# Step order of the retention/pooling middle section, with a tidy of the norm-rounding, group-sum and interleaving helpers

A Trainium2 kernel in raw Bass, reviewed for correctness before it was run.

## The reference

~~~python
import jax, jax.numpy as jnp
from jax import lax
import numpy as np
D_MODEL = 1024
BATCH = 1
SEQ = 512
DEPTH = 2
DEC_BATCH = 1
DEC_SEQ = 32
PAST_LEN = 1024
CHUNK = 64
POOL_WINDOWS = (2, 4, 8, 16)
POOL_GROUPS = len(POOL_WINDOWS)
POOL_WIDTH = D_MODEL // 2
POOL_GD = POOL_WIDTH // POOL_GROUPS
POOL_BUF = max(POOL_WINDOWS) - 1
RET_HEADS = 4
RET_DK = D_MODEL // 8
RET_DV = D_MODEL // 8
RET_WIDTH = RET_HEADS * RET_DV
N_BRANCH = 2
IN_WIDTH = POOL_WIDTH + 4 * RET_WIDTH + N_BRANCH * D_MODEL
D_FF = ((8 * D_MODEL // 3 + 127) // 128) * 128
N_MOD = 9
ROPE_BASE = 10000.0
EPS = 1e-6
kernel_name = "hybrid_pool_retention_streaming_step"
F32 = jnp.float32
def rmsnorm(x, g):
    xf = x.astype(F32)
    r = lax.rsqrt(jnp.mean(xf * xf, axis=-1, keepdims=True) + EPS)
    return (xf * r).astype(x.dtype) * g
def swiglu(h, w_up, w_down):
    a, b = jnp.split(h @ w_up, 2, axis=-1)
    return (jax.nn.silu(a) * b) @ w_down
def rope(x, pos):
    half = x.shape[-1] // 2
    inv = ROPE_BASE ** (-jnp.arange(half, dtype=F32) / half)
    ang = pos.astype(F32)[:, None] * inv[None, :]
    cos = jnp.cos(ang)[None, :, None, :]
    sin = jnp.sin(ang)[None, :, None, :]
    x1 = x[..., :half].astype(F32)
    x2 = x[..., half:].astype(F32)
    return jnp.concatenate([x1 * cos - x2 * sin, x2 * cos + x1 * sin], axis=-1).astype(x.dtype)
def log_gammas():
    return jnp.log1p(-jnp.exp2(-5.0 - jnp.arange(RET_HEADS, dtype=F32)))
def pool_mix(u, buf, start, pool_map, pool_scale):
    B, T, P = u.shape
    L = POOL_BUF
    full = jnp.concatenate([buf.astype(u.dtype), u], axis=1)
    cs0 = jnp.pad(jnp.cumsum(full.astype(F32), axis=1), ((0, 0), (1, 0), (0, 0)))
    pos = start + jnp.arange(T)
    ys = []
    for gi, w in enumerate(POOL_WINDOWS):
        sl = slice(gi * POOL_GD, (gi + 1) * POOL_GD)
        s = cs0[:, L + 1:L + 1 + T, sl] - cs0[:, L + 1 - w:L + 1 - w + T, sl]
        cnt = jnp.minimum(w, pos + 1).astype(F32)
        ys.append((s / cnt[None, :, None]).astype(u.dtype) - u[..., sl])
    y = jnp.stack(ys, axis=2)
    y = jnp.einsum("btgc,gcd->btgd", y, pool_map).reshape(B, T, P) * pool_scale
    return y, full[:, -L:]
def retention(q, k, v, state):
    B, T, H, dk = q.shape
    dv = v.shape[-1]
    blk = min(CHUNK, T)
    n = T // blk
    lg = log_gammas()
    i = jnp.arange(blk, dtype=F32)
    diff = i[:, None] - i[None, :]
    dmask = jnp.where(diff[None] >= 0, jnp.exp(lg[:, None, None] * jnp.maximum(diff, 0.0)[None]), 0.0)
    xi = jnp.exp(lg[None, :] * (i[:, None] + 1.0))
    zeta = jnp.exp(lg[None, :] * (blk - 1.0 - i[:, None]))
    g_blk = jnp.exp(lg * blk)
    def to_chunks(a):
        return a.astype(F32).reshape(B, n, blk, H, a.shape[-1]).transpose(1, 0, 2, 3, 4)
    def step(S, inp):
        qc, kc, vc = inp
        sc = jnp.einsum("bihd,bjhd->bhij", qc, kc) * dmask[None]
        inner = jnp.einsum("bhij,bjhe->bihe", sc, vc)
        cross = jnp.einsum("bihd,bhde->bihe", qc, S) * xi[None, :, :, None]
        S = g_blk[None, :, None, None] * S + jnp.einsum("bjhd,bjhe->bhde", kc * zeta[None, :, :, None], vc)
        return S, inner + cross
    S, ys = lax.scan(step, state.astype(F32), (to_chunks(q), to_chunks(k), to_chunks(v)))
    y = ys.transpose(1, 0, 2, 3, 4).reshape(B, T, H, dv)
    return y, S
def layer(x, c, start, pool_buf, ret_state, w_ada, b_ada, norm_g, w_up1, w_down1, w_up2, w_down2,
          w_in, pool_map, pool_scale, w_pool_out, ret_gn, w_ret_out, w_o):
    B, T, D = x.shape
    mod = (jax.nn.silu(c) @ w_ada + b_ada).reshape(B, N_MOD, 1, D)
    h = rmsnorm(x, norm_g[0]) * (1 + mod[:, 1]) + mod[:, 0]
    x = x + 0.5 * mod[:, 2] * swiglu(h, w_up1, w_down1)
    h = rmsnorm(x, norm_g[1]) * (1 + mod[:, 4]) + mod[:, 3]
    z = h @ w_in
    cuts = np.cumsum([POOL_WIDTH, RET_WIDTH, RET_WIDTH, RET_WIDTH, RET_WIDTH]).tolist()
    z_pool, z_q, z_k, z_v, z_g, z_gate = jnp.split(z, cuts, axis=-1)
    pool_y, new_buf = pool_mix(z_pool, pool_buf, start, pool_map, pool_scale)
    pos = start + jnp.arange(T)
    q = rope(z_q.reshape(B, T, RET_HEADS, RET_DK), pos)
    k = rope(z_k.reshape(B, T, RET_HEADS, RET_DK), pos) * (RET_DK ** -0.5)
    v = z_v.reshape(B, T, RET_HEADS, RET_DV)
    y, new_state = retention(q, k, v, ret_state)
    mu = jnp.mean(y, axis=-1, keepdims=True)
    var = jnp.mean(jnp.square(y - mu), axis=-1, keepdims=True)
    yn = ((y - mu) * lax.rsqrt(var + EPS)).reshape(B, T, RET_WIDTH).astype(x.dtype) * ret_gn
    ret_y = jax.nn.silu(z_g) * yn
    gates = jax.nn.sigmoid(z_gate.astype(F32)).astype(x.dtype).reshape(B, T, N_BRANCH, D)
    merged = gates[:, :, 0] * (pool_y @ w_pool_out) + gates[:, :, 1] * (ret_y @ w_ret_out)
    x = x + mod[:, 5] * (merged @ w_o)
    h = rmsnorm(x, norm_g[2]) * (1 + mod[:, 7]) + mod[:, 6]
    x = x + 0.5 * mod[:, 8] * swiglu(h, w_up2, w_down2)
    return x, new_buf, new_state.astype(ret_state.dtype)
def trunk(x, c, start, pool_bufs, ret_states, w_ada, b_ada, norm_g, w_up1, w_down1, w_up2, w_down2,
          w_in, pool_map, pool_scale, w_pool_out, ret_gn, w_ret_out, w_o, final_g):
    bufs, states = [], []
    for l in range(DEPTH):
        x, nb, ns = layer(x, c, start, pool_bufs[l], ret_states[l], w_ada[l], b_ada[l], norm_g[l],
                          w_up1[l], w_down1[l], w_up2[l], w_down2[l], w_in[l], pool_map[l],
                          pool_scale[l], w_pool_out[l], ret_gn[l], w_ret_out[l], w_o[l])
        bufs.append(nb)
        states.append(ns)
    return rmsnorm(x, final_g), jnp.stack(bufs, axis=0), jnp.stack(states, axis=0)
def setup_inputs(seed: int = 0) -> dict:
    key = jax.random.key(seed)
    ks = jax.random.split(key, 24)
    D = D_MODEL
    def nrm(k, shape, s):
        return jax.random.normal(k, shape, jnp.float32) * s
    return {
        "x_prompt": nrm(ks[0], (BATCH, SEQ, D), 1.0),
        "x_sample": nrm(ks[1], (DEC_BATCH, DEC_SEQ, D), 1.0),
        "c_prompt": nrm(ks[2], (BATCH, D), 1.0),
        "c_sample": nrm(ks[3], (DEC_BATCH, D), 1.0),
        "cache_pool": nrm(ks[4], (DEPTH, DEC_BATCH, POOL_BUF, POOL_WIDTH), 1.0),
        "state_ret": nrm(ks[5], (DEPTH, DEC_BATCH, RET_HEADS, RET_DK, RET_DV), 0.3),
        "w_ada": nrm(ks[6], (DEPTH, D, N_MOD * D), 0.5 * D ** -0.5),
        "b_ada": nrm(ks[7], (DEPTH, N_MOD * D), 0.01),
        "norm_g": 1.0 + nrm(ks[8], (DEPTH, 3, D), 0.1),
        "w_up1": nrm(ks[9], (DEPTH, D, 2 * D_FF), D ** -0.5),
        "w_down1": nrm(ks[10], (DEPTH, D_FF, D), D_FF ** -0.5),
        "w_up2": nrm(ks[11], (DEPTH, D, 2 * D_FF), D ** -0.5),
        "w_down2": nrm(ks[12], (DEPTH, D_FF, D), D_FF ** -0.5),
        "w_in": nrm(ks[13], (DEPTH, D, IN_WIDTH), D ** -0.5),
        "pool_map": nrm(ks[14], (DEPTH, POOL_GROUPS, POOL_GD, POOL_GD), POOL_GD ** -0.5),
        "pool_scale": 1.0 + nrm(ks[15], (DEPTH, POOL_WIDTH), 0.1),
        "w_pool_out": nrm(ks[16], (DEPTH, POOL_WIDTH, D), POOL_WIDTH ** -0.5),
        "ret_gn": 1.0 + nrm(ks[17], (DEPTH, RET_WIDTH), 0.1),
        "w_ret_out": nrm(ks[18], (DEPTH, RET_WIDTH, D), RET_WIDTH ** -0.5),
        "w_o": nrm(ks[19], (DEPTH, D, D), D ** -0.5),
        "final_g": 1.0 + nrm(ks[20], (D,), 0.1),
    }
def reference(x_prompt, x_sample, c_prompt, c_sample, cache_pool, state_ret, w_ada, b_ada, norm_g,
              w_up1, w_down1, w_up2, w_down2, w_in, pool_map, pool_scale, w_pool_out, ret_gn,
              w_ret_out, w_o, final_g):
    zero_bufs = jnp.zeros((DEPTH, x_prompt.shape[0], POOL_BUF, POOL_WIDTH), x_prompt.dtype)
    zero_states = jnp.zeros((DEPTH, x_prompt.shape[0], RET_HEADS, RET_DK, RET_DV), F32)
    y_prompt, pool_prompt, ret_prompt = trunk(
        x_prompt, c_prompt, 0, zero_bufs, zero_states, w_ada, b_ada, norm_g, w_up1, w_down1,
        w_up2, w_down2, w_in, pool_map, pool_scale, w_pool_out, ret_gn, w_ret_out, w_o, final_g)
    y_sample, pool_sample, ret_sample = trunk(
        x_sample, c_sample, PAST_LEN, cache_pool, state_ret, w_ada, b_ada, norm_g, w_up1, w_down1,
        w_up2, w_down2, w_in, pool_map, pool_scale, w_pool_out, ret_gn, w_ret_out, w_o, final_g)
    return (y_prompt, y_sample, pool_prompt, ret_prompt, pool_sample, ret_sample)
_drawn_inputs = setup_inputs
def setup_inputs(seed=0):
    import zlib
    import numpy as np
    out = dict(_drawn_inputs(seed))
    spreads = {}
    factors = {'ret_gn': 3.525}
    for name, (base, spread) in spreads.items():
        noise = np.random.default_rng([zlib.crc32(name.encode()), seed]).standard_normal(out[name].shape)
        drawn = base * np.exp(spread * noise) if base else spread * noise
        out[name] = __import__('jax').numpy.asarray(drawn.astype(out[name].dtype))
    for name, factor in factors.items():
        out[name] = (out[name] * factor).astype(out[name].dtype)
    return out
~~~

## The kernel before

This version passed the check below.

Parts that the change does not touch are left out, as marked.

~~~python
from contextlib import ExitStack
import numpy as np
import concourse.bass as bass
from concourse import mybir
ALU = mybir.AluOpType
ACT = mybir.ActivationFunctionType
F32 = mybir.dt.float32
F32R = mybir.dt.float32r
P = 128
D = 1024
TP, TS = 512, 32
T = TP + TS
HT = T // 2
KD = D // P
DEPTH = 2
FF = 2816
HK = FF // P // 2
HEADS, DK = 4, 128
GROUPS, HALO = 4, 15
WINDOWS = (2, 4, 8, 16)
PW = HALO + TP + HALO + TS
S0 = HALO + TP + HALO
SLOT = 2 * KD * P
EPS = 1e-6
N_MOD = 9
SETS = 3
CHUNKS = 6
JB = TP // P
TOK = JB + 1
C_POOL, C_Q, C_K, C_V, C_G, C_GATE = (512 * n for n in range(6))
PARTS = ((0, 0, HT, 0, 0), (1, 0, TP - HT, HT, 0), (1, TP - HT, HT, TP, 1))
SPANS = ((0, TP), (TP, T))
R_B, R_N, R_PS, R_GN, R_FG, R_ALL = 0, 72, 96, 100, 104, 112
R_CACHE = HALO * GROUPS
K_ID, K_ONE, K_COS, K_SIN, K_MASK = 0, 128, 256, 256 + T, 256 + 2 * T
K_XI = K_MASK + HEADS * TP
K_ZETA = K_XI + HEADS * TS
K_ZETAS = K_ZETA + HEADS * JB
K_GBLK = K_ZETAS + HEADS
K_INV = K_GBLK + HEADS
K_EPS = K_INV + GROUPS * 16
K_ALL = K_EPS + 1
UNITS = 128
PAIR0, PAIR1 = 111, 103
STEPS = 225
MID = (("pool", 0), ("w", 0), ("qk", 0), ("w", 1), ("win", 0), ("win", 1), ("v", 0), ("w", 0), ("qk", 1),
       ("head", 0), ("w", 1), ("split", 0), ("pool", 1), ("mean", 0), ("w", 0), ("qk", 2), ("var", 0), ("head", 1),
       ("w", 1), ("norm", 0), ("split", 1), ("win", 2), ("v", 1), ("mean", 1), ("w", 0), ("qk", 3),
       ("var", 1), ("head", 2), ("w", 1), ("norm", 1), ("split", 2), ("win", 3), ("g", 0), ("mean", 2), ("map", 0), ("w", 0),
       ("var", 2), ("head", 3), ("w", 1), ("gate", 0), ("norm", 2), ("split", 3), ("g", 1), ("ret", 0),
       ("mean", 3), ("w", 0), ("map", 1), ("var", 3), ("w", 1), ("norm", 3), ("gate", 1), ("ret", 1))
SLOTS = {}
for step_ in MID:
    if step_[0] in ("qk", "v", "pool", "map", "g"):
        SLOTS[step_] = len(SLOTS) % 2
NONE = (None, None)
SMALLS = ((0, 1), (2, 3))
class Tally:
    def __init__(self, each, start=0):
# ... lines 60 to 64 left out
class Layers:
    def __init__(self, eng, tallies, passed):
        self.eng, self.tallies, self.passed = eng, tallies, passed
    def fence(self):
        self.eng.sem_inc(self.passed, 1)
    def layers(self, body):
        self.fence()
        with self.eng.Fori(0, DEPTH) as layer:
# ... lines 73 to 77 left out
        for t in self.tallies:
            t.start, t.n, t.layer = t.start + DEPTH * t.each, 0, 0
    def repeat(self, count, body, **adds):
        before = {t: t.n for t in self.tallies}
        self.fence()
# ... lines 83 to 92 left out
def trunk_kernel(nc, x_prompt, x_sample, c_prompt, c_sample, cache_pool, state_ret, w_ada, b_ada,
# ... lines 94 to 97 left out
    with ctx:
        def sb(name, shape, dt=F32, stack=ctx):
            return stack.enter_context(nc.sbuf_tensor(name, [P, *shape], dt))
        def sem(name):
            return ctx.enter_context(nc.semaphore(name))
# ... lines 103 to 153 left out
        acc = ctx.enter_context(nc.psum_tensor("acc", [P, 4, 512], F32))
        ps_mod = ctx.enter_context(nc.psum_tensor("ps_mod", [P, 512], F32))
        ps_misc = ctx.enter_context(nc.psum_tensor("ps_misc", [P, 512], F32))
        ps_sum = ctx.enter_context(nc.psum_tensor("ps_sum", [P, 2, 512], F32))
# ... lines 158 to 372 left out
        def _(pe):
# ... lines 374 to 487 left out
            def ffn(with_ada):
                for half in range(2):
# ... lines 490 to 503 left out
                    u_t.step(2 * HK)
                    pe.wait_ge(u_ready, u_t.at())
                    def two_down(i):
                        for e in range(2):
# ... lines 508 to 515 left out
                    loops.repeat(KD // 2, two_down, unit=2, pair0=1, pair1=1)
            def head(hd):
                own = slice(hd * DK, (hd + 1) * DK)
                take(0)
                pe.wait_ge(acc_free[1], pair1.at(0))
                for b in range(JB):
                    pe.matmul(acc[:, 0, b * P:(b + 1) * P], k[:, hd, b * P:(b + 1) * P], ident,
# ... lines 523 to 525 left out
                def scores(b):
                    pe.matmul(bank[b % 2][:, 0:TP - b * P], k[:, hd, b * P:(b + 1) * P], q[:, hd, b * P:TP],
                              start=True, stop=True).then_inc(sc_ready, 1)
                def values(b):
                    mask_t.step()
                    pe.wait_ge(masked_ok, mask_t.at())
                    pe.matmul(ps_sum[:, 0, b * P:TP], v[:, b, own], masked[:, b % 2, 0:TP - b * P],
                              start=(b == 0), stop=(b == JB - 1))
                if hd == 0:
                    layers.step()
                    pe.wait_ge(s_landed, layers.at() * 16)
                scores(0)
                if hd < 2:
                    tails.step()
                    pe.wait_ge(tails_ok, tails.at())
                scores(1)
                pe.wait_ge(y_copied, y_t.at(1))
                values(0)
                scores(2)
# ... lines 545 to 550 left out
                mask_t.step(2)
                pe.wait_ge(masked_ok, mask_t.at())
                pe.matmul(ps_sum[:, 1, 64:64 + TS], v[0:TS, JB, own], masked_s[0:TS, :], start=True, stop=False)
                pe.matmul(ps_sum[:, 1, 64:64 + TS], s_old[:, hd, :], q_xi[:, :], start=False, stop=True)\
                    .then_inc(y_ready, 1)
                y_t.step()
                pe.wait_ge(acc_free[0], pair0.at(1))
                take(1)
                for b in range(JB):
                    pe.matmul(acc[:, 2, 0:DK], kz[:, b, :], v[:, b, own], start=(b == 0), stop=(b == JB - 1))
                done(1, pe.matmul(acc[:, 3, 0:DK], kz[0:TS, JB, :], v[0:TS, JB, own], start=True, stop=True))
            def group_sum():
                p = 0
                gn_t.step()
                pe.wait_ge(gn_split, gn_t.at())
                take(p)
                for hf in range(2):
                    for b, part in enumerate((gn_hi, gn_lo)):
                        last = pe.matmul(acc[:, 2 * p + hf, 0:HT], ones[:, :], part[:, cols(hf)],
                                         start=(b == 0), stop=(b == 1))
                done(p, last)
            def middle():
                for kind, n in MID:
                    slot = SLOTS.get((kind, n))
                    if (kind, n) == MID[0]:
                        first_unit(slot)
                    elif kind in ("qk", "g", "pool"):
                        block_unit(slot)
                    if kind == "pool":
                        pe.wait_ge(acc_free[1], pair1.at(1))
                        for s, c0 in enumerate((HALO + TP - HALO, PW - HALO)):
                            for b in range(2):
                                last = pe.matmul(ps_misc[0:HALO, (2 * s + b) * P:(2 * s + b + 1) * P],
                                                 pf[:, b, c0:c0 + HALO], ident, is_transpose=True, start=True, stop=True)
                        last.then_inc(tails_t, 1)
                    elif kind == "v":
                        begin_unit()
                        w = w_view(slot, "p (k n) -> p k n", SLOT, k=KD)
                        for t in range(TOK):
                            p = (n * TOK + t) % 2
                            rows = P if t < JB else TS
                            take(p)
                            done(p, product(acc[0:rows, 2 * p, 0:256],
# ... lines 594 to 635 left out
                                    for hf in range(2):
                                        for n, (c, d) in enumerate(((0, 0), (0, 1), (1, 0))):
                                            last = mm(acc[:, 2 * b + hf, 0:HT], w[c][:, kk, b * P:(b + 1) * P],
                                                      (m_hi, m_lo)[d][:, kk, cols(hf)],
                                                      start=(kk == 0 and n == 0), stop=(kk == 3 and n == 2))
                                done(b, last)
                    loops.repeat(2, outs, unit=2, pair0=2, pair1=2)
            def one_layer(layer):
                column_sums(KD)
                loops.repeat(CHUNKS // 2, lambda i: [ada_big(ps_mod, (0, 1), 1), ada_big(ps_misc, (2, 3), 1)], unit=4, chunk=2)
                turn_mods()
                ffn(True)
                column_sums(KD)
                middle()
                column_sums(KD)
                ffn(False)
            pe.wait_ge(rows_copied, 5)
            loops.layers(one_layer)
            column_sums(KD)
# ... lines 655 to 659 left out
                    take(p)
                else:
                    pe.wait_ge(out_copied, t - 1)
                for kk in range(KD):
                    last = pe.matmul(acc[0:rows, 2 * p + kk // 4, (kk % 4) * P:(kk % 4 + 1) * P],
                                     x[:, kk, t * P:t * P + rows], ident, is_transpose=True, start=True, stop=True)
                done(p, last)
        @block.scalar
        def _(act):
            land0, land1, land2, land3, ada, used, pair0, pair1, chunk, sets, norms, squares, scale_t, pf_t, y_t, gated_t, gn_t = \
                made = tallies(land0=(UNITS // 2 - 3, 0), land1=(UNITS // 2 - 3, 0), land2=(3, 0), land3=(3, 0), ada=(40, 0),
                               used=(30, 0), pair0=(PAIR0, 0), pair1=(PAIR1, 0), chunk=(26, 0), sets=(3, 0),
                               norms=(3, 0), squares=(24, 0), scale=(24, 0), pf=(2, 0), y=(4, 0), gated=(4, 0),
                               gn=(8, 0))
            pairs, lands = (pair0, pair1), (land0, land1, land2, land3)
            loops = Layers(act, made, passed)
            act.sem_inc(mod_copied, 2)
            act.sem_inc(y_copied, 1)
            act.sem_inc(tails_out, 32)
            for p in range(2):
                act.sem_inc(s_out[p], 32)
            for p in range(2):
# ... lines 682 to 691 left out
            def ada_high():
                act.wait_ge(ada_landed, ada.at(1) * 16)
                act.activation(ada_hi[:, :, :], ada_raw[:, :, :], ACT.Copy).then_inc(ada_rounded, 1)
                ada.step()
            def copy_row(row, bank=ps_mod):
                chunk.step()
                act.wait_ge(mod_sum, chunk.at())
                act.activation(mod_row[0:4, row, :], bank[0:4, :], ACT.Copy).then_inc(mod_copied, 1)
            def used_chunk():
                chunk.step()
                act.wait_ge(mod_sum, chunk.at())
            def big_row(row, bank, slots):
                used_chunk()
# ... lines 705 to 712 left out
            def copy_mods():
                sets.step()
                act.wait_ge(mod_turned, sets.at())
                act.activation(mod_t[:, :, :].rearrange("p a b -> p (a b)"), ps_misc[:, 0:96], ACT.Copy)\
                    .then_inc(mod_cols, 1)
            def square(n, par, x_new):
                act.wait_ge(*x_new)
                act.wait_ge(sq_split, squares.at(1))
                act.activation(tmp[:, par, :], x[:, n, :], ACT.Square)
                act.activation(h_hi[:, n, :], x[:, n, :], ACT.Square).then_inc(x_squared, 1)
                squares.step()
            def norm_root():
                norms.step()
                act.wait_ge(sums_ready, norms.at())
                act.activation(halves(rstd[:, :]), ps_sum[:, :, 0:HT], ACT.Sqrt, scale=1.0 / D, bias=eps)\
                    .then_inc(root_ok, 1)
            def round_h(s, between={}):
                for kk in range(KD):
                    scale_t.step()
                    act.wait_ge(scaled, scale_t.at())
                    for g, (a, b) in enumerate(SPANS):
                        last = act.activation(h_hi[:, kk, a:b], scaled_x(kk)[:, a:b], ACT.Identity,
                                              bias=coef[:, s, 0, kk, g:g + 1], scale=1.0)
                    if kk % 2:
                        for g, (a, b) in enumerate(SPANS):
                            last = act.activation(scaled_x(kk)[:, a:b], scaled_x(kk)[:, a:b], ACT.Identity,
                                                  bias=coef[:, s, 0, kk, g:g + 1], scale=1.0)
                    last.then_inc(h_rounded, 1)
                    if kk in between:
                        between[kk]()
            for kk in range(KD):
                pairs[kk % 2].step()
                square(kk, kk % 2, (acc_free[kk % 2], pairs[kk % 2].at(1)))
            act.wait_ge(rows_t, 1)
            for layer in range(DEPTH):
                o = layer * 192
                act.activation(vec_t[:, layer * R_ALL:(layer + 1) * R_ALL], ps_misc[:, o:o + R_ALL], ACT.Copy)\
                    .then_inc(rows_copied, 1)
                act.activation(cache_t[:, layer * R_CACHE:(layer + 1) * R_CACHE],
                               ps_misc[:, o + R_ALL:o + R_ALL + R_CACHE], ACT.Copy).then_inc(rows_copied, 1)
            act.activation(c_silu[:, :], ps_misc[:, R_ALL + R_CACHE:R_ALL + R_CACHE + 2 * KD], ACT.Silu)\
                .then_inc(c_ok, 1)
# ... lines 755 to 759 left out
            def ffn(with_ada, last_stage):
                for half in range(2):
                    q0 = half
                    def run(smalls, row):
                        for hf in range(2):
                            wait_group(hf)
                            act.activation(acted[:, hf, 0, :], acc[:, 2 * hf, 0:HT], ACT.Silu).then_inc(acted_ok, 1)
                            if smalls[hf] == 3:
                                copy_row(row)
                            elif smalls[hf] is not None:
                                used.step()
                                act.wait_ge(ada_used, used.at())
                                ada_high()
                    def two_up(i):
                        if with_ada:
                            ada_high()
                        for e in range(2):
                            split((q0 + e) % 2)
                            run(SMALLS[e] if with_ada else NONE, i + 1)
                    if half == 0 and with_ada:
                        round_h(0, {1: used_chunk, 2: lambda: split(q0), 3: lambda: copy_row(0)})
                        split(1 - q0)
                    elif half == 0:
                        round_h(2)
                    elif with_ada:
                        big_row(0, ps_mod, (q0, 1 - q0))
                    n = int(with_ada)
                    run(NONE, 0)
                    loops.repeat(HK // 2, two_up, land0=1, land1=1, pair0=2, pair1=2, ada=4 * n,
                                 used=3 * n, chunk=n)
                    split(q0)
                    if with_ada:
                        copy_mods()
                    def down(n, e, more=True):
                        down_steps(n, e, half == 1)
                        if more:
# ... lines 796 to 803 left out
            def middle():
                def head(hd):
                    wait_group(0)
                    for b in range(JB):
                        act.activation(kz[:, b, :], acc[:, 0, b * P:(b + 1) * P], ACT.Copy,
                                       scale=const[:, K_ZETA + hd * JB + b:K_ZETA + hd * JB + b + 1])
                    act.activation(kz[0:TS, JB, :], acc[0:TS, 1, 0:P], ACT.Copy,
                                   scale=const[0:TS, K_ZETAS + hd:K_ZETAS + hd + 1]).then_inc(acc_free[0], 1)
                    y_t.step()
                    act.wait_ge(y_ready, y_t.at())
                    act.activation(q[:, hd, 0:TP], ps_sum[:, 0, :], ACT.Copy)
                    act.activation(q[:, hd, TP:T], ps_sum[:, 1, 64:64 + TS], ACT.Copy).then_inc(y_copied, 1)
                    pairs[1].step()
                    act.wait_ge(acc_free[1], pair1.at(1))
                    act.dma_start(ret_prompt.rearrange("l a h p n -> p l (a h) n")[:, loops.layer, hd, :],
                                  s_new[hd % 2][:, 0, :]).then_inc(s_out[hd % 2], 16)
                    act.dma_start(ret_sample.rearrange("l a h p n -> p l (a h) n")[:, loops.layer, hd, :],
                                  s_new[hd % 2][:, 1, :]).then_inc(s_out[hd % 2], 16)
                for kind, n in MID:
# ... lines 823 to 826 left out
                    if kind == "qk":
                        if n >= 2:
                            act.wait_ge(gn_split, gn_t.at())
                        for hf in range(2):
                            wait_group(hf)
# ... lines 832 to 835 left out
                    elif kind == "v":
                        for t in range(TOK):
                            p, rows = (n * TOK + t) % 2, (P if t < JB else TS)
                            wait_group(p)
                            act.activation(v[0:rows, t, n * 256:(n + 1) * 256], acc[0:rows, 2 * p, 0:256], ACT.Copy)\
                                .then_inc(acc_free[p], 1)
                    elif kind == "pool":
                        pf_t.step()
                        act.wait_ge(halo_ready, pf_t.at())
                        for hf in range(2):
                            wait_group(hf)
                            if hf == 0:
                                act.activation(pf[:, :, HALO:HALO + HT], pair_banks(0), ACT.Copy)\
                                    .then_inc(acc_free[0], 1)
                            else:
                                act.activation(pf[:, :, HALO + HT:HALO + TP], acc[:, 2:4, 0:TP - HT], ACT.Copy)
                                act.activation(pf[:, :, S0:PW], acc[:, 2:4, TP - HT:HT], ACT.Copy)\
                                    .then_inc(acc_free[1], 1)
                        act.wait_ge(tails_t, pf_t.at())
                        for s in range(2):
                            last = act.activation(pool_rows[0:HALO, s, n * 256:(n + 1) * 256],
                                                  ps_misc[0:HALO, s * 256:(s + 1) * 256], ACT.Copy)
                        last.then_inc(tails_ok, 1)
                        if n == 1:
                            act.wait_ge(tails_ok, pf_t.at())
                            for s, out in enumerate((pool_prompt, pool_sample)):
                                act.dma_start(out.rearrange("l a t f -> t l (a f)")[:, loops.layer, :],
                                              pool_rows[0:HALO, s, :]).then_inc(tails_out, 16)
                    elif kind == "map":
                        for e in range(2):
                            wait_group(e)
                            act.activation(halves(map_tile(2 * n + e)), pair_banks(e), ACT.Copy,
                                           scale=vec_t[:, bass.ds(loops.layer * R_ALL + (R_PS + 2 * n + e), 1)])\
                                .then_inc(acc_free[e], 1)
                    elif kind == "head":
                        head(n)
                    elif kind == "mean":
                        pairs[0].step()
                        act.wait_ge(acc_free[0], pair0.at(1))
                        act.activation(tmp[:, 0, :], q[:, n, :], ACT.Square).then_inc(gn_squared, 1)
                    elif kind == "var":
                        wait_group(0)
                        act.activation(halves(rstd[:, :]), pair_banks(0), ACT.Sqrt, scale=1.0 / DK, bias=eps)\
                            .then_inc(acc_free[0], 1)
                    elif kind == "g":
                        for hf in range(2):
                            wait_group(hf)
                            if n:
                                act.wait_ge(gated, gated_t.at(1))
                                gated_t.step()
                            act.activation(acted[:, hf, :, :], pair_banks(hf), ACT.Silu).then_inc(acc_free[hf], 1)
                gated_t.step(2)
                act.wait_ge(gated, gated_t.at())
                for mh in range(2):
                    def gate_out(i):
                        for hf in range(2):
                            wait_group(hf)
                            act.activation(acted[:, hf, :, :], pair_banks(hf), ACT.Tanh, scale=0.5)\
                                .then_inc(acc_free[hf], 1)
                        split(0)
                        for hf in range(2):
# ... lines 897 to 908 left out
            def one_layer(layer):
# ... lines 910 to 915 left out
                def ada_rows(i):
                    for e, bank in enumerate((ps_mod, ps_misc)):
                        big_row(i * 2 + e, bank, (2 * e, 2 * e + 1))
                loops.repeat(CHUNKS // 2 - 1, ada_rows, land0=1, land1=1, land2=1, land3=1, chunk=4)
                big_row(CHUNKS - 2, ps_mod, (0, 1))
                big_row(CHUNKS - 1, ps_misc, None)
                copy_mods()
                ffn(True, False)
                norm_root()
                round_h(1)
                middle()
                norm_root()
                ffn(False, True)
                act.wait_ge(tails_out, layer * 32 + 64)
            loops.layers(one_layer)
            norm_root()
            for t in range(TOK):
                p, rows = t % 2, (P if t < JB else TS)
                wait_group(p)
                if t >= 2:
                    act.wait_ge(out_done[p], 16 * (t // 2))
                act.activation(y_out[0:rows, p, :].rearrange("p (b n) -> p b n", b=2), acc[0:rows, 2 * p:2 * p + 2, :],
                               ACT.Copy).then_inc(out_copied, 1)
            act.wait_ge(tails_out, 32 * DEPTH + 32)
            for p in range(2):
                act.wait_ge(s_out[p], 64 * DEPTH + 32)
        @block.vector
        def _(dve):
            unit, ada, pair0, pair1, sets, norms, h_t, odd_t, rounded_t, u_t, swap_t, tails, mask_t, sc_t, y_t, gn_t, sq_t, sums_t, gated_t, \
                steps, layers = made = tallies(
                    unit=(UNITS, 0), ada=(40, 0), pair0=(PAIR0, 0), pair1=(PAIR1, 0), sets=(3, 0), norms=(3, 0),
                    h=(12, 0), odd=(12, 0), rounded=(24, 0), u=(88, 0), swap=(8, 0), tails=(2, 0), mask=(24, 0), sc=(20, 0),
                    y=(4, 0), gn=(8, 0), sq=(4, 0), sums=(10, 0), gated=(4, 0), steps=(STEPS, 0), layers=(1, 0))
            pairs = (pair0, pair1)
            loops = Layers(dve, made, passed)
            dve.sem_inc(w_split, 2)
            dve.sem_inc(ada_split, 1)
            dve.sem_inc(sq_split, 2)
            def step(ins):
                ins.then_inc(dve_step, 1)
                steps.step()
            def settled():
                dve.wait_ge(dve_step, steps.at())
            def f(ap):
                return ap.bitcast(F32)
            def cols(hf):
                return slice(hf * HT, (hf + 1) * HT)
            def two_parts(hi, lo, src, done):
                step(dve.tensor_copy(hi, src))
                settled()
                dve.tensor_tensor(lo, src, f(hi), ALU.subtract).then_inc(done, 1)
            def freed(p):
                dve.wait_ge(acc_free[p], pairs[p].at(1))
            def split(p):
                dve.wait_ge(w_rounded, unit.at(1))
                dve.tensor_tensor(w_lo[p][:, :], raw[p][:, :], f(w_hi[p][:, :]), ALU.subtract).then_inc(w_split, 1)
                unit.step()
            def ada_low():
                dve.wait_ge(ada_rounded, ada.at(1))
                dve.tensor_tensor(ada_lo[:, :, :], ada_raw[:, :, :], f(ada_hi[:, :, :]), ALU.subtract)\
                    .then_inc(ada_split, 1)
                ada.step()
            def coefficients(s, layer):
                sets.step()
                dve.wait_ge(mod_cols, sets.at())
                for g in range(2):
                    step(dve.scalar_tensor_tensor(mod_s[:, :, g], mod_t[:, :, g], 1.0, mod_t[:, :, 2 + g],
# ... lines 983 to 991 left out
                    step(dve.scalar_tensor_tensor(coef[:, s, 1, :, g], mod_s[:, KD:2 * KD, g], 1.0,
                                                  vec_t[:, bass.ds(o + (R_N + KD * s), KD)], ALU.add, ALU.mult))
                step(dve.tensor_scalar(coef[:, s, 2, :, :], mod_s[:, 2 * KD:, :], 0.5, None, ALU.mult))
                settled()
            def reciprocal_root():
                norms.step()
                dve.wait_ge(root_ok, norms.at())
                step(dve.reciprocal(rstd[:, :], rstd[:, :]))
                settled()
            def make_h(s, between=None):
                def scale(kk):
                    for g, (a, b) in enumerate(SPANS):
                        last = dve.scalar_tensor_tensor(scaled_x(kk)[:, a:b], x[:, kk, a:b],
                                                        coef[:, s, 1, kk, g:g + 1], rstd[:, a:b], ALU.mult, ALU.mult)
                    last.then_inc(scaled, 1)
                scale(0)
                for kk in range(0, KD, 2):
                    if kk >= 4:
                        dve.wait_ge(h_ready[1], odd_t.at(kk // 2 - 1))
                    scale(kk + 1)
                    if kk + 2 < KD:
                        if kk >= 2:
                            dve.wait_ge(h_ready[0], h_t.at())
                        scale(kk + 2)
                    h_t.step()
                    rounded_t.step()
                    dve.wait_ge(h_rounded, rounded_t.at())
                    rounded_t.step()
                    for g, (a, b) in enumerate(SPANS):
                        last = dve.scalar_tensor_tensor(h_lo[:, kk, a:b], scaled_x(kk)[:, a:b],
                                                        coef[:, s, 0, kk, g:g + 1], f(h_hi[:, kk, a:b]),
                                                        ALU.add, ALU.subtract)
                    last.then_inc(h_ready[0], 1)
                    if kk == 2 and between:
                        between()
                odd_t.step(KD // 2)
                dve.wait_ge(h_ready[1], odd_t.at())
            def update_x(n, p, s):
                dve.wait_ge(acc_ready[p], pairs[p].at(1))
                pairs[p].step()
                for hf, a, b, c, g in PARTS:
                    last = dve.scalar_tensor_tensor(x[:, n, c:c + b - a], acc[:, 2 * p + hf, a:b],
                                                    coef[:, s, 2, n, g:g + 1], x[:, n, c:c + b - a],
                                                    ALU.mult, ALU.add)
                last.then_inc(acc_free[p], 1)
            dve.wait_ge(ident_in, 16)
            dve.tensor_copy(ones[:, :], const[:, K_ONE:K_ONE + P]).then_inc(dve_step, 1)
            steps.step()
            for kk in range(KD):
# ... lines 1041 to 1043 left out
                dve.tensor_copy(x[:, kk, 0:TP], acc[:, 2 * p, :])
                dve.tensor_copy(x[:, kk, TP:T], acc[:, 2 * p + 1, 0:TS]).then_inc(acc_free[p], 1)
            dve.wait_ge(c_ok, 1)
            c_by = c_silu[:, :].rearrange("p (g k) -> p k g", g=2)
            step(dve.tensor_copy(c_parts[:, :, 0:2], c_by))
            settled()
            dve.tensor_tensor(c_parts[:, :, 2:4], c_by, f(c_parts[:, :, 0:2]), ALU.subtract).then_inc(rows_copied, 1)
            dve.wait_ge(const_in, 16)
            def ffn(layer, s, with_ada, last_stage):
                for half in range(2):
                    q0 = half
                    if half == 0:
                        make_h(s, (lambda: split(q0)) if with_ada else None)
                    elif with_ada:
                        split(q0)
                    if with_ada:
                        split(1 - q0)
                    def up(j, smalls):
                        for hf in range(2):
                            u_t.step()
                            dve.wait_ge(acted_ok, u_t.at())
                            dve.tensor_tensor(prod[:, hf, 0, :], acted[:, hf, 0, :], acc[:, 2 * hf + 1, 0:HT], ALU.mult)\
                                .then_inc(acc_free[hf], 1)
                            pairs[hf].step()
                            freed(hf)
                            two_parts(u_hi[:, j, cols(hf)], u_lo[:, j, cols(hf)], prod[:, hf, 0, :], u_ready)
                            if smalls[hf] in (0, 1, 2):
                                ada_low()
                    def two_up(i):
                        if with_ada:
                            ada_low()
                        for e in range(2):
# ... lines 1076 to 1080 left out
                    if with_ada:
                        coefficients(half + 1, layer)
                    def down(n, e, more=True):
                        update_x(n, e, s)
                        if more:
# ... lines 1086 to 1092 left out
            def window_means(g, b):
                w = WINDOWS[g]
                sums_t.step(g + 1)
                dve.wait_ge(doubled, sums_t.at())
                src, other = win[g % 2], win[(g + 1) % 2]
                step(dve.tensor_tensor(first[:, :], src[:, HALO:HALO + 16],
# ... lines 1099 to 1105 left out
                two_parts(yp_hi[:, g, :], yp_lo[:, g, :], other[:, 0:T], yp_ready)
            def head(hd, layer):
                for b in range(JB):
                    sc_t.step()
                    dve.wait_ge(sc_ready, sc_t.at())
                    n = TP - b * P
                    dve.tensor_tensor(masked[:, b % 2, 0:n], const[:, K_MASK + hd * TP:K_MASK + hd * TP + n],
                                      (ps_mod, ps_misc)[b % 2][:, 0:n], ALU.mult).then_inc(masked_ok, 1)
                sc_t.step()
                dve.wait_ge(sc_ready, sc_t.at())
                dve.tensor_tensor(masked_s[0:TS, :], const[0:TS, K_MASK + hd * TP:K_MASK + hd * TP + TS],
                                  ps_sum[0:TS, 1, 0:TS], ALU.mult).then_inc(masked_ok, 1)
                dve.tensor_tensor(q_xi[:, :], q[:, hd, TP:T], const[:, K_XI + hd * TS:K_XI + (hd + 1) * TS],
                                  ALU.mult).then_inc(masked_ok, 1)
                pair0.step()
                dve.wait_ge(acc_ready[1], pair1.at(1))
                pair1.step()
                dve.wait_ge(s_out[hd % 2], layer * 64 + (32 * (hd // 2) + 32))
                dve.scalar_tensor_tensor(s_new[hd % 2][:, 1, :], s_old[:, hd, :], const[:, K_GBLK + hd:K_GBLK + hd + 1],
                                         acc[:, 3, 0:DK], ALU.mult, ALU.add)
                dve.tensor_copy(s_new[hd % 2][:, 0, :], acc[:, 2, 0:DK]).then_inc(acc_free[1], 1)
            def middle(layer):
                for kind, n in MID:
                    if kind == "w":
                        split(n)
                    if kind == "qk":
                        for hf in range(2):
                            swap_t.step()
                            dve.wait_ge(swapped, swap_t.at())
                            z = tmp[:, hf, :].rearrange("p (a t) -> p a t", a=2)
                            for a, (dst, scale) in enumerate(((q, 1.0), (k, DK ** -0.5))):
# ... lines 1137 to 1255 left out
_INS = ["x_prompt", "x_sample", "c_prompt", "c_sample", "cache_pool", "state_ret", "w_ada", "b_ada", "norm_g",
        "w_up1", "w_down1", "w_up2", "w_down2", "w_in", "pool_map", "pool_scale", "w_pool_out", "ret_gn",
        "w_ret_out", "w_o", "final_g"]
_OUTS = [((1, TP, D), "float32"), ((1, TS, D), "float32"), ((DEPTH, 1, HALO, 512), "float32"),
         ((DEPTH, 1, HEADS, DK, DK), "float32"), ((DEPTH, 1, HALO, 512), "float32"),
         ((DEPTH, 1, HEADS, DK, DK), "float32")]
def constants():
# ... lines 1263 to 1269 left out
    out[:, K_COS:K_COS + T] = np.tile(np.cos(ang), (2, 1))
# ... lines 1271 to 1284 left out
def kernel(**inputs):
# ... lines 1286 to 1289 left out
    for name in _INS:
        a = np.ascontiguousarray(inputs[name])
        arrays[f"in_{name}"] = a
        args.append(nc.dram_tensor(f"in_{name}", a.shape, mybir.dt.from_np(a.dtype), kind="ExternalInput").ap())
    arrays["in_consts"] = constants()
    args.append(nc.dram_tensor("in_consts", (P, K_ALL), F32, kind="ExternalInput").ap())
    for i, (shape, dtype) in enumerate(_OUTS):
        args.append(nc.dram_tensor(f"out_{i}", shape, mybir.dt.from_np(np.dtype(dtype)), kind="ExternalOutput").ap())
# ... lines 1298 to 1301 left out
~~~

## The change

The change lets ScalarE take the root of head 2's variance, and so free accumulator pair 0, before it rounds the next weight unit in slot 0. PE can then start head 3 sooner. The rest is tidying: `round_h` handles one column block per call and its callers place the interleaved work, `make_h` takes a slot number instead of a callback, and `group_sum` names pair 0 directly. Long lines are wrapped with the tallies unchanged.

~~~diff
--- before.py
+++ after.py
@@ -44,11 +44,11 @@
 PAIR0, PAIR1 = 111, 103
 STEPS = 225
 MID = (("pool", 0), ("w", 0), ("qk", 0), ("w", 1), ("win", 0), ("win", 1), ("v", 0), ("w", 0), ("qk", 1),
        ("head", 0), ("w", 1), ("split", 0), ("pool", 1), ("mean", 0), ("w", 0), ("qk", 2), ("var", 0), ("head", 1),
-       ("w", 1), ("norm", 0), ("split", 1), ("win", 2), ("v", 1), ("mean", 1), ("w", 0), ("qk", 3),
-       ("var", 1), ("head", 2), ("w", 1), ("norm", 1), ("split", 2), ("win", 3), ("g", 0), ("mean", 2), ("map", 0), ("w", 0),
-       ("var", 2), ("head", 3), ("w", 1), ("gate", 0), ("norm", 2), ("split", 3), ("g", 1), ("ret", 0),
+       ("w", 1), ("norm", 0), ("split", 1), ("win", 2), ("v", 1), ("mean", 1), ("w", 0), ("qk", 3), ("var", 1),
+       ("head", 2), ("w", 1), ("norm", 1), ("split", 2), ("win", 3), ("g", 0), ("mean", 2), ("map", 0),
+       ("var", 2), ("w", 0), ("head", 3), ("w", 1), ("gate", 0), ("norm", 2), ("split", 3), ("g", 1), ("ret", 0),
        ("mean", 3), ("w", 0), ("map", 1), ("var", 3), ("w", 1), ("norm", 3), ("gate", 1), ("ret", 1))
 SLOTS = {}
 for step_ in MID:
     if step_[0] in ("qk", "v", "pool", "map", "g"):
@@ -559,17 +559,16 @@
                 for b in range(JB):
                     pe.matmul(acc[:, 2, 0:DK], kz[:, b, :], v[:, b, own], start=(b == 0), stop=(b == JB - 1))
                 done(1, pe.matmul(acc[:, 3, 0:DK], kz[0:TS, JB, :], v[0:TS, JB, own], start=True, stop=True))
             def group_sum():
-                p = 0
                 gn_t.step()
                 pe.wait_ge(gn_split, gn_t.at())
-                take(p)
+                take(0)
                 for hf in range(2):
                     for b, part in enumerate((gn_hi, gn_lo)):
-                        last = pe.matmul(acc[:, 2 * p + hf, 0:HT], ones[:, :], part[:, cols(hf)],
+                        last = pe.matmul(acc[:, hf, 0:HT], ones[:, :], part[:, cols(hf)],
                                          start=(b == 0), stop=(b == 1))
-                done(p, last)
+                done(0, last)
             def middle():
                 for kind, n in MID:
                     slot = SLOTS.get((kind, n))
                     if (kind, n) == MID[0]:
@@ -580,9 +579,10 @@
                         pe.wait_ge(acc_free[1], pair1.at(1))
                         for s, c0 in enumerate((HALO + TP - HALO, PW - HALO)):
                             for b in range(2):
                                 last = pe.matmul(ps_misc[0:HALO, (2 * s + b) * P:(2 * s + b + 1) * P],
-                                                 pf[:, b, c0:c0 + HALO], ident, is_transpose=True, start=True, stop=True)
+                                                 pf[:, b, c0:c0 + HALO], ident, is_transpose=True, start=True,
+                                                 stop=True)
                         last.then_inc(tails_t, 1)
                     elif kind == "v":
                         begin_unit()
                         w = w_view(slot, "p (k n) -> p k n", SLOT, k=KD)
@@ -641,9 +641,10 @@
                                 done(b, last)
                     loops.repeat(2, outs, unit=2, pair0=2, pair1=2)
             def one_layer(layer):
                 column_sums(KD)
-                loops.repeat(CHUNKS // 2, lambda i: [ada_big(ps_mod, (0, 1), 1), ada_big(ps_misc, (2, 3), 1)], unit=4, chunk=2)
+                loops.repeat(CHUNKS // 2, lambda i: [ada_big(ps_mod, (0, 1), 1), ada_big(ps_misc, (2, 3), 1)],
+                             unit=4, chunk=2)
                 turn_mods()
                 ffn(True)
                 column_sums(KD)
                 middle()
@@ -665,12 +666,13 @@
                                      x[:, kk, t * P:t * P + rows], ident, is_transpose=True, start=True, stop=True)
                 done(p, last)
         @block.scalar
         def _(act):
-            land0, land1, land2, land3, ada, used, pair0, pair1, chunk, sets, norms, squares, scale_t, pf_t, y_t, gated_t, gn_t = \
-                made = tallies(land0=(UNITS // 2 - 3, 0), land1=(UNITS // 2 - 3, 0), land2=(3, 0), land3=(3, 0), ada=(40, 0),
-                               used=(30, 0), pair0=(PAIR0, 0), pair1=(PAIR1, 0), chunk=(26, 0), sets=(3, 0),
-                               norms=(3, 0), squares=(24, 0), scale=(24, 0), pf=(2, 0), y=(4, 0), gated=(4, 0),
+            land0, land1, land2, land3, ada, used, pair0, pair1, chunk, sets, norms, squares, scale_t, pf_t, y_t, \
+                gated_t, gn_t = made = tallies(
+                               land0=(UNITS // 2 - 3, 0), land1=(UNITS // 2 - 3, 0), land2=(3, 0), land3=(3, 0),
+                               ada=(40, 0), used=(30, 0), pair0=(PAIR0, 0), pair1=(PAIR1, 0), chunk=(26, 0),
+                               sets=(3, 0), norms=(3, 0), squares=(24, 0), scale=(24, 0), pf=(2, 0), y=(4, 0), gated=(4, 0),
                                gn=(8, 0))
             pairs, lands = (pair0, pair1), (land0, land1, land2, land3)
             loops = Layers(act, made, passed)
             act.sem_inc(mod_copied, 2)
@@ -725,22 +727,19 @@
                 norms.step()
                 act.wait_ge(sums_ready, norms.at())
                 act.activation(halves(rstd[:, :]), ps_sum[:, :, 0:HT], ACT.Sqrt, scale=1.0 / D, bias=eps)\
                     .then_inc(root_ok, 1)
-            def round_h(s, between={}):
-                for kk in range(KD):
-                    scale_t.step()
-                    act.wait_ge(scaled, scale_t.at())
+            def round_h(s, kk):
+                scale_t.step()
+                act.wait_ge(scaled, scale_t.at())
+                for g, (a, b) in enumerate(SPANS):
+                    last = act.activation(h_hi[:, kk, a:b], scaled_x(kk)[:, a:b], ACT.Identity,
+                                          bias=coef[:, s, 0, kk, g:g + 1], scale=1.0)
+                if kk % 2:
                     for g, (a, b) in enumerate(SPANS):
-                        last = act.activation(h_hi[:, kk, a:b], scaled_x(kk)[:, a:b], ACT.Identity,
+                        last = act.activation(scaled_x(kk)[:, a:b], scaled_x(kk)[:, a:b], ACT.Identity,
                                               bias=coef[:, s, 0, kk, g:g + 1], scale=1.0)
-                    if kk % 2:
-                        for g, (a, b) in enumerate(SPANS):
-                            last = act.activation(scaled_x(kk)[:, a:b], scaled_x(kk)[:, a:b], ACT.Identity,
-                                                  bias=coef[:, s, 0, kk, g:g + 1], scale=1.0)
-                    last.then_inc(h_rounded, 1)
-                    if kk in between:
-                        between[kk]()
+                last.then_inc(h_rounded, 1)
             for kk in range(KD):
                 pairs[kk % 2].step()
                 square(kk, kk % 2, (acc_free[kk % 2], pairs[kk % 2].at(1)))
             act.wait_ge(rows_t, 1)
@@ -776,12 +775,20 @@
                         for e in range(2):
                             split((q0 + e) % 2)
                             run(SMALLS[e] if with_ada else NONE, i + 1)
                     if half == 0 and with_ada:
-                        round_h(0, {1: used_chunk, 2: lambda: split(q0), 3: lambda: copy_row(0)})
+                        for kk in range(KD):
+                            round_h(0, kk)
+                            if kk == 1:
+                                used_chunk()
+                            elif kk == 2:
+                                split(q0)
+                            elif kk == 3:
+                                copy_row(0)
                         split(1 - q0)
                     elif half == 0:
-                        round_h(2)
+                        for kk in range(KD):
+                            round_h(2, kk)
                     elif with_ada:
                         big_row(0, ps_mod, (q0, 1 - q0))
                     n = int(with_ada)
                     run(NONE, 0)
@@ -921,9 +928,10 @@
                 big_row(CHUNKS - 1, ps_misc, None)
                 copy_mods()
                 ffn(True, False)
                 norm_root()
-                round_h(1)
+                for kk in range(KD):
+                    round_h(1, kk)
                 middle()
                 norm_root()
                 ffn(False, True)
                 act.wait_ge(tails_out, layer * 32 + 64)
@@ -940,13 +948,13 @@
             for p in range(2):
                 act.wait_ge(s_out[p], 64 * DEPTH + 32)
         @block.vector
         def _(dve):
-            unit, ada, pair0, pair1, sets, norms, h_t, odd_t, rounded_t, u_t, swap_t, tails, mask_t, sc_t, y_t, gn_t, sq_t, sums_t, gated_t, \
-                steps, layers = made = tallies(
+            unit, ada, pair0, pair1, sets, norms, h_t, odd_t, rounded_t, u_t, swap_t, tails, mask_t, sc_t, y_t, \
+                gn_t, sq_t, sums_t, gated_t, steps, layers = made = tallies(
                     unit=(UNITS, 0), ada=(40, 0), pair0=(PAIR0, 0), pair1=(PAIR1, 0), sets=(3, 0), norms=(3, 0),
-                    h=(12, 0), odd=(12, 0), rounded=(24, 0), u=(88, 0), swap=(8, 0), tails=(2, 0), mask=(24, 0), sc=(20, 0),
-                    y=(4, 0), gn=(8, 0), sq=(4, 0), sums=(10, 0), gated=(4, 0), steps=(STEPS, 0), layers=(1, 0))
+                    h=(12, 0), odd=(12, 0), rounded=(24, 0), u=(88, 0), swap=(8, 0), tails=(2, 0), mask=(24, 0),
+                    sc=(20, 0), y=(4, 0), gn=(8, 0), sq=(4, 0), sums=(10, 0), gated=(4, 0), steps=(STEPS, 0), layers=(1, 0))
             pairs = (pair0, pair1)
             loops = Layers(dve, made, passed)
             dve.sem_inc(w_split, 2)
             dve.sem_inc(ada_split, 1)
@@ -997,9 +1005,9 @@
                 norms.step()
                 dve.wait_ge(root_ok, norms.at())
                 step(dve.reciprocal(rstd[:, :], rstd[:, :]))
                 settled()
-            def make_h(s, between=None):
+            def make_h(s, slot=None):
                 def scale(kk):
                     for g, (a, b) in enumerate(SPANS):
                         last = dve.scalar_tensor_tensor(scaled_x(kk)[:, a:b], x[:, kk, a:b],
                                                         coef[:, s, 1, kk, g:g + 1], rstd[:, a:b], ALU.mult, ALU.mult)
@@ -1021,10 +1029,10 @@
                         last = dve.scalar_tensor_tensor(h_lo[:, kk, a:b], scaled_x(kk)[:, a:b],
                                                         coef[:, s, 0, kk, g:g + 1], f(h_hi[:, kk, a:b]),
                                                         ALU.add, ALU.subtract)
                     last.then_inc(h_ready[0], 1)
-                    if kk == 2 and between:
-                        between()
+                    if kk == 2 and slot is not None:
+                        split(slot)
                 odd_t.step(KD // 2)
                 dve.wait_ge(h_ready[1], odd_t.at())
             def update_x(n, p, s):
                 dve.wait_ge(acc_ready[p], pairs[p].at(1))
@@ -1052,19 +1060,19 @@
             def ffn(layer, s, with_ada, last_stage):
                 for half in range(2):
                     q0 = half
                     if half == 0:
-                        make_h(s, (lambda: split(q0)) if with_ada else None)
+                        make_h(s, q0 if with_ada else None)
                     elif with_ada:
                         split(q0)
                     if with_ada:
                         split(1 - q0)
                     def up(j, smalls):
                         for hf in range(2):
                             u_t.step()
                             dve.wait_ge(acted_ok, u_t.at())
-                            dve.tensor_tensor(prod[:, hf, 0, :], acted[:, hf, 0, :], acc[:, 2 * hf + 1, 0:HT], ALU.mult)\
-                                .then_inc(acc_free[hf], 1)
+                            dve.tensor_tensor(prod[:, hf, 0, :], acted[:, hf, 0, :], acc[:, 2 * hf + 1, 0:HT],
+                                              ALU.mult).then_inc(acc_free[hf], 1)
                             pairs[hf].step()
                             freed(hf)
                             two_parts(u_hi[:, j, cols(hf)], u_lo[:, j, cols(hf)], prod[:, hf, 0, :], u_ready)
                             if smalls[hf] in (0, 1, 2):
~~~

## The check

The check is the build for the chip, then a run in the instruction-level simulator with its race detector on. The run must end, and the outputs must be finite and agree with the reference within bounds. The ways it can end:

A. it passes
B. a data race: two accesses to the same memory (SBUF, PSUM or DRAM) that nothing orders, a PSUM bank conflict among them
C. a semaphore race: a wait that different increments can meet, or an increment or clear that is not ordered with a wait and can change what the wait sees
D. deadlock or hang: instructions wait on each other for ever, whether the build finds the cycle, the simulator stops, or the run times out
E. NaN or inf turns up in an output or on the way
F. wrong values: finite, but they differ from the reference by more than the check allows
G. a read of memory that was never written or still holds another tile's data, or an access out of bounds
H. the build refuses the kernel: no space, an operand or instruction that the hardware rules do not allow, or a check of the builder such as low-precision accumulation
I. the chip stops the program with an error

## The review, before the run

The only change to instruction order is in `MID`. `("map", 0), ("w", 0), ("var", 2), ("head", 3)` becomes `("map", 0), ("var", 2), ("w", 0), ("head", 3)`. PE, ScalarE and VectorE each walk this table, so all of them move together.

**Deadlock around the swap (highest risk).**
- ScalarE's `var` now blocks in `wait_group(0)` before it rounds slot 0, so PE's `var 2` must not need that slot.
- `SLOTS` counts only qk, v, pool, map and g. Their order is unchanged: g0 in 0, map0 in 1, g1 in 0, map1 in 1.
- The moved `w 0` refills slot 0 for `("g", 1)`, which follows head 3. PE's `map 0` uses slot 1, filled by the `("w", 1)` after head 2.
- PE's `group_sum` needs only `gn_split`, `ones` and `take(0)`. Head 3 reads q, k, v, kz and state, and no weight slot.
- VectorE's `w 0` waits on `w_rounded`, which ScalarE now posts after var 2. PE's var 2 needs the `gn_split` that follows head 2's `gn_squared`, and VectorE's mean and var steps both precede its `w 0`. No cycle closes.

**Weight buffers `raw[0]`, `w_hi[0]`, `w_lo[0]`.**
- PE's last read of slot 0 is g0. ScalarE has waited for both g0 groups (`wait_group(hf)`) before either position of `w 0`, so a later overwrite is only safer.
- VectorE follows through `dve.wait_ge(w_rounded, unit.at(1))`.
- Splits still alternate 0, 1, 0, 1. The global counts of `w_rounded` and `w_split`, and the per-slot land counts, therefore keep their meaning.

**`rstd`.**
- ScalarE's var 2 overwrites it, and head 1's `norm` must be finished with it.
- `norm 1` precedes `mean 2` in VectorE's order. PE's var sum waits for head 2's split of the squares, and ScalarE waits for PE. The chain does not pass through `w 0`.

**PSUM pair 0.**
- map0 is freed by ScalarE, var 2 takes the pair, ScalarE's root frees it, and head 3's `take(0)` follows. Increments of `acc_free[0]` stay serial.
- The totals 111 and 103 for the pairs, 128 units and 225 steps are unchanged, because no step is added or dropped.

**Implicit ordering lost by VectorE.**
- Its old wait on `w_rounded` also placed it after ScalarE's map0 before var 2. Only the var step now comes before that wait, and `w 0` still precedes head 3.
- VectorE's body for `var` is among the lines not shown, so this place deserves the least trust. A read there of a map0 result covered only by that wait would be exposed. The mean, var and norm work concerns q, `rstd` and pair 0, so this is unlikely.

**`round_h`.**
- The body per `kk` is identical: one `scale_t.step()`, the two spans, the odd in-place pass, one increment of `h_rounded`.
- The callers run all eight `kk`. `used_chunk`, `split(q0)` and `copy_row(0)` still follow `kk` 1, 2 and 3. Sets 1 and 2 run with nothing between, as before.

**`make_h`.**
- `split(slot)` follows `kk == 2` with slot `q0 = 0`. The test `is not None` matters because slot 0 is falsy, and it is written correctly.
- A hidden call passing a callback would break. ScalarE's `round_h(1)` had no interleaving, so the matching call should pass none.

**`group_sum`.** With `p = 0`, `acc[:, 2 * p + hf]` equals `acc[:, hf]`, and the take and done arguments match.

**Tallies.** Names and keywords match one for one: 17 on ScalarE and 21 on VectorE. The line continuations are valid Python.

**Numerics, shapes, initial contents.** Operands, dtypes and access patterns are the same, and no buffer is new.

Chances: A 94%, B 2%, C 1%, D 1%, E 0.3%, F 0.7%, G 0.3%, H 0.5%, I 0.2%.

Forecast: A.

## The result

The version passed the check.

## Which parts matter

Each of these was run through the same check:

- the change without its part at lines 584 to 645 (from `pf[:, b, c0:c0 + HALO], ident, is_transpose=True, start=True, stop=Tru`) of the kernel before: passed the check

## Why

**The moved step.** The one change to instruction order is in `MID`: `("var", 2), ("w", 0), ("head", 3)` replaces `("w", 0), ("var", 2), ("head", 3)`. A `w` step rounds and splits the next weight unit, and it takes no accumulator pair. PE's order on pair 0 therefore stays `map 0`, `var 2`, `head 3`, and the totals `PAIR0, PAIR1 = 111, 103` still fit.

**Why no cycle closes.** ScalarE now blocks at `wait_group(0)` for `var 2` before it rounds slot 0. `SLOTS` gives g0 slot 0, map0 slot 1, g1 slot 0 and map1 slot 1. The moved `w 0` thus fills the slot for `("g", 1)`, which comes after head 3. PE's `var 2` runs `group_sum`, which needs `pe.wait_ge(gn_split, gn_t.at())`, `ones` and `take(0)`, and no weight slot. No printed step before the moved one waits for what it produces.

**Slot 0 while in use.** PE's last product from slot 0 before the refill is g0. ScalarE has evacuated both g0 groups, each after `wait_group(hf)`, before either position of `w 0`. VectorE's split follows through `dve.wait_ge(w_rounded, unit.at(1))`. The `w` steps still alternate 0, 1 through the table, so one shared count of `w_rounded` still names the right slot. If the step had gone past the `("w", 1)` after head 3, the slots would have come as 1, 0. VectorE's count would still match, since it walks the same table, but PE's unit for g1 could be released by the split of slot 1. That is inferred from the shared count and was not run.

**`rstd`.** ScalarE's root for head 2 overwrites what `norm 1` reads. VectorE has `norm 1` ahead of `split 2` in the table, PE waits on `gn_split`, and ScalarE waits on PE. That chain does not need `w 0`.

**The helper rewrites.** `round_h(s, kk)` keeps one `scale_t.step()` and one `h_rounded` increment per block. The caller for set 0 still runs `used_chunk`, `split(q0)` and `copy_row(0)` after blocks 1, 2 and 3. In `make_h` the test is `slot is not None`. The slot passed is 0, so a plain truth test would have dropped one VectorE split per layer and left `w_split` short (not run). `acc[:, hf, 0:HT]` is the old index with `p = 0`.

**What the runs settle.** The whole version passed. The run without the part at lines 584 to 645 also passed, but that part only wraps two long lines, so it does not isolate the moved step or the helpers, which it still contains. The version before, which holds all the old forms, passed as well. No run isolates the `MID` swap. VectorE's bodies for `var` and `norm`, PE's branch for `var` and its `begin_unit`, ScalarE's branch for `w` and the loading of `raw` are among lines left out. That they depend only on the waits described here is consistent with the pass and is not read from code. Whether the new order is faster is not shown.

## On a chip

The pass covers one simulated timing with the race detector, and no chip run is shown. The Trainium skill's VectorE page says back-to-back dependent VectorE instructions can read stale data without a semaphore, and the VectorE bodies for `var` and `norm` are not printed, so that part cannot be confirmed by reading. Any gain in time from the new step order is also open.

## The review in hindsight

The forecast was right. The step that decided it was finding the consumer of the moved `w 0`: `SLOTS` gives slot 0 to `("g", 1)`, after head 3, while `var 2` on PE needs only `gn_split`, `ones` and `take(0)`. That answered most of the deadlock question from printed code; PE's branch for `var` and VectorE's increments of `gn_split` are not printed. The check that `slot is not None` handles slot 0 was also the right detail to test.

The doubtful place it named, VectorE's lost wait on `w_rounded` before `var 2`, was a sensible choice. It could have been narrowed further. ScalarE runs `map 0` before its `var 2` root, so any VectorE wait on that root also falls after `map 0`; whether and where VectorE waits on it is hidden. The review left the refill of `raw[0]` by DMA untraced, but its issuing code is among the lines left out.

## What to carry to other kernels

When a shared step table is reordered, find the first consumer of what the moved step produces and check that no step it was moved behind needs it. Then check that the count on each shared semaphore still names the same buffer, here by confirming that the slots still alternate. When a callback becomes an index argument, check how index 0 is tested. A run with only line wrapping removed does not isolate a reorder in the same change.
